# A change to a kernel

A Trainium2 kernel in raw Bass. Each change is traced through the code before it is run; then its result is given, and at the end why.

## The inputs

From the reference program:

~~~python
D_MODEL = 1024
BATCH = 1
SEQ = 1024
DEPTH = 1
POOL_WIDTH = D_MODEL // 2
POOL_WINDOWS = (2, 4, 8, 16)
POOL_GROUP = POOL_WIDTH // len(POOL_WINDOWS)
LRU_WIDTH = D_MODEL - POOL_WIDTH
LRU_HEADS = 8
LRU_HEAD_DIM = LRU_WIDTH // LRU_HEADS
CONV_WIDTH = 4
LRU_C = 8.0
MIX_WIDTH = POOL_WIDTH + LRU_WIDTH
IN_WIDTH = POOL_WIDTH + 2 * LRU_WIDTH
D_FF = ((8 * D_MODEL // 3 + 255) // 256) * 256
EPS = 1e-6
kernel_name = "hymba_pool_rglru_block"
_drawn_inputs = setup_inputs
def setup_inputs(seed: int = 0) -> dict:
    key = jax.random.key(seed)
    ks = jax.random.split(key, 24)
    f32 = jnp.float32
    def nrm(k, shape, fan_in):
        return jax.random.normal(k, shape, f32) * (fan_in ** -0.5)
    def gain(k, shape):
        return 1.0 + 0.05 * jax.random.normal(k, shape, f32)
    x = jax.random.normal(ks[0], (BATCH, SEQ, D_MODEL), f32)
    ln1_g = gain(ks[1], (DEPTH, D_MODEL))
    w_in = nrm(ks[2], (DEPTH, D_MODEL, IN_WIDTH), D_MODEL)
    pool_w = nrm(ks[3], (DEPTH, len(POOL_WINDOWS), POOL_GROUP, POOL_GROUP), POOL_GROUP)
    pool_scale = 1.0 + 0.1 * jax.random.normal(ks[4], (DEPTH, POOL_WIDTH), f32)
    conv_w = nrm(ks[5], (DEPTH, CONV_WIDTH, LRU_WIDTH), CONV_WIDTH)
    conv_b = 0.02 * jax.random.normal(ks[6], (DEPTH, LRU_WIDTH), f32)
    w_a = nrm(ks[7], (DEPTH, LRU_HEADS, LRU_HEAD_DIM, LRU_HEAD_DIM), LRU_HEAD_DIM)
    b_a = 0.02 * jax.random.normal(ks[8], (DEPTH, LRU_WIDTH), f32)
    w_i = nrm(ks[9], (DEPTH, LRU_HEADS, LRU_HEAD_DIM, LRU_HEAD_DIM), LRU_HEAD_DIM)
    b_i = 0.02 * jax.random.normal(ks[10], (DEPTH, LRU_WIDTH), f32)
    u = jax.random.uniform(ks[11], (DEPTH, LRU_WIDTH), f32, minval=0.9, maxval=0.999)
    s = u ** (1.0 / LRU_C)
    lam = jnp.log(s) - jnp.log1p(-s)
    gn_pool_g = gain(ks[12], (DEPTH, POOL_WIDTH))
    gn_lru_g = gain(ks[13], (DEPTH, LRU_WIDTH))
    w_out = nrm(ks[14], (DEPTH, MIX_WIDTH, D_MODEL), MIX_WIDTH)
    ln2_g = gain(ks[15], (DEPTH, D_MODEL))
    w_ffn_gate = nrm(ks[16], (DEPTH, D_MODEL, D_FF), D_MODEL)
    w_ffn_up = nrm(ks[17], (DEPTH, D_MODEL, D_FF), D_MODEL)
    w_ffn_down = nrm(ks[18], (DEPTH, D_FF, D_MODEL), D_FF)
    lnf_g = gain(ks[19], (D_MODEL,))
    return {"x": x, "ln1_g": ln1_g, "w_in": w_in, "pool_w": pool_w, "pool_scale": pool_scale,
            "conv_w": conv_w, "conv_b": conv_b, "w_a": w_a, "b_a": b_a, "w_i": w_i, "b_i": b_i,
            "lam": lam, "gn_pool_g": gn_pool_g, "gn_lru_g": gn_lru_g, "w_out": w_out,
            "ln2_g": ln2_g, "w_ffn_gate": w_ffn_gate, "w_ffn_up": w_ffn_up,
            "w_ffn_down": w_ffn_down, "lnf_g": lnf_g}
def setup_inputs(seed=0):
    import zlib
    import numpy as np
    out = dict(_drawn_inputs(seed))
    spreads = {}
    factors = {'b_a': 21.86, 'b_i': 8.0}
    for name, (base, spread) in spreads.items():
        noise = np.random.default_rng([zlib.crc32(name.encode()), seed]).standard_normal(out[name].shape)
        drawn = base * np.exp(spread * noise) if base else spread * noise
        out[name] = __import__('jax').numpy.asarray(drawn.astype(out[name].dtype))
    for name, factor in factors.items():
        out[name] = (out[name] * factor).astype(out[name].dtype)
    return out
~~~

## The kernel

This version passes the check below. Parts that the changes do not touch are left out, as marked.

~~~python
from contextlib import ExitStack
import concourse.bass as bass
from concourse import mybir
F32 = mybir.dt.float32
F32R = mybir.dt.float32r
ALU = mybir.AluOpType
AX = mybir.AxisListType
ACT = mybir.ActivationFunctionType
P = 128
KIB = 1024
def hymba_pool_rglru_block(nc, x, ln1_g, w_in, pool_w, pool_scale, conv_w, conv_b, w_a, b_a, w_i, b_i,
                           lam, gn_pool_g, gn_lru_g, w_out, ln2_g, w_gate, w_up, w_down, lnf_g, out):
    S, D = x.shape[1], x.shape[2]
    HALF = S // 2
    TT = S // P
    KT = D // P
    GW = pool_w.shape[1] * pool_w.shape[2]
    GT = GW // P
    TAPS = conv_w.shape[1]
# ... lines 20 to 25 left out
    WINDOWS = (2, 4, 8, 16)
    EPS = 1e-6
    LRU_C = 8.0
    COLS = list(range(GT, 2 * GT)) + list(range(GT)) + list(range(2 * GT, 3 * GT))
    NC_IN = len(COLS)
    POOL0, GATE0 = GT, 2 * GT
# ... lines 32 to 38 left out
    with ExitStack() as ctx:
        BASE = (nc.sbuf_base + 255) // 256 * 256
        ctx.enter_context(nc.sbuf_tensor("arena", [P, 207 * 256], F32))
        def at(name, kib, shape, dt=F32):
            return nc.alloc_sbuf_tensor_at(name, shape, dt, offset=BASE + int(kib * KIB))
        h = at("h", 0, [P, TT, D])
        nT_hi = at("nT_hi", 32, [P, KT, S], F32R)
        nT_lo = at("nT_lo", 64, [P, KT, S], F32R)
        w_raw = at("w_raw", 96, [P, 2, KT, P])
        w_hi = [at(f"w_hi{s}", 104 + 4 * s, [P, KT, P], F32R) for s in range(2)]
        w_lo = [at(f"w_lo{s}", 112 + 4 * s, [P, KT, P], F32R) for s in range(2)]
        xc = [at(f"xc{s}", 120 + 4 * s, [P, S]) for s in range(2)]
        w2_raw = at("w2_raw", 156.25, [P, KT, P])
        w2_hi = at("w2_hi", 160.25, [P, KT, P], F32R)
        w2_lo = at("w2_lo", 164.25, [P, KT, P], F32R)
        xs = [at(f"xs{t}", 168.25 + 4 * t, [P, D]) for t in range(4)]
        sumA = at("sumA", 128, [P, PAD + S])
        sumB = at("sumB", 132.125, [P, PAD + S])
        rg = at("rg", 136.25, [P, S])
        ig = at("ig", 140.25, [P, S])
# ... lines 59 to 65 stand in the diff
        wo_hi = [at("wo_hi0", 120, [P, GT, 512], F32R), at("wo_hi1", 136, [P, GT, 512], F32R), None,
                 at("wo_hi3", 184.25, [P, GT, 512], F32R)]
        wo_lo = [at("wo_lo0", 128, [P, GT, 512], F32R), at("wo_lo1", 144, [P, GT, 512], F32R)]
        wo_hi[2] = wo_hi[0]
        wo_lo3 = [at("wo_lo3_0", 192.25, [P, 2, 512], F32R), at("wo_lo3_1", 108, [P, 2, 512], F32R)]
        y0_hi = [at(f"y0_hi{m}", 104 + 2 * m if m < 2 else 32 + 2 * m, [P, GT, P], F32R) for m in range(TT)]
        y0_lo = [at(f"y0_lo{m}", 112 + 2 * m if m < 2 else 64 + 2 * m, [P, GT, P], F32R) for m in range(TT)]
        y1_hi = at("y1_hi", 152.25, [P, GT, S], F32R)
        y1_lo = at("y1_lo", 168.25, [P, GT, S], F32R)
        sq_scr = at("sq_scr", 196.25, [P, 512])
        pw_hi, pw_lo = at("pw_hi", 200.5, [P, GT, P], F32R), at("pw_lo", 188.25, [P, GT, P], F32R)
        pd_hi = [at(f"pd_hi{p}", (164.25, 160.25, 164.25, 148.25)[p], [P, S], F32R) for p in range(GT)]
        pd_lo = [at(f"pd_lo{s}", 120 + 4 * s, [P, S], F32R) for s in range(2)]
# ... lines 79 to 100 left out
        def part(base, first, tokens):
            return [base + 4 * (first + k) + 2 * tokens for k in range(KH)]
# ... lines 103 to 142 left out
        sp = at("sp", 205.5, [P, 8, GT])
# ... lines 144 to 152 left out
        psum = [ctx.enter_context(nc.psum_tensor(f"bank{b}", [P, 512], F32)) for b in range(8)]
        pj, pg, pt = psum[0:4], psum[4:6], psum[6:8]
# ... lines 155 to 157 left out
        rows_in, grow_in, small_in = sem("rows_in"), sem("grow_in"), sem("small_in")
# ... lines 159 to 162 left out
        turned_in = sem("turned_in")
# ... lines 164 to 172 left out
        zeroed = sem("zeroed")
# ... lines 174 to 182 left out
        exp_ok = sem("exp_ok")
        vec_ok = sem("vec_ok")
        g_col_ok = sem("g_col_ok")
        u_ok = sem("u_ok")
        u_first_ok = sem("u_first_ok")
        rb_ok = sem("rb_ok")
        gate_evac = sem("gate_evac")
# ... lines 190 to 204 left out
        dve_step = sem("dve_step")
        abs_ok, decay_ok = sem("abs_ok"), sem("decay_ok")
# ... lines 207 to 210 left out
        xc_ok = sem("xc_ok")
# ... lines 212 to 239 left out
        gates_ok = sem("gates_ok")
# ... lines 241 to 254 left out
        def v(name, j):
            return vec[:, VEC[name] + j:VEC[name] + j + 1]
        def f32(ap):
            return ap.bitcast(F32)
        def heads(b):
            return slice(b * HD, (b + 1) * HD)
        def cols(c):
            return slice(c * P, (c + 1) * P)
        def half(i):
            return slice(i * HALF, (i + 1) * HALF)
# ... lines 265 to 282 left out
        OPENS = ("M1", "M6", "M5")
# ... lines 284 to 329 left out
        D_QUAD = {"M6": (0, 1), "M2": (0, 0), "M7": (1, 1), "M5": (1, 1), "M4": (1, 0), "M3": (0, 1)}
        TAIL_K = range(NP - 4, NP)
        ADD_AT = {NP * (PRODUCTS.index(pr) + 1) + STEPS - 1 + m: (pr, m)
                  for pr in ("M6", "M2", "M7", "M5", "M4") for m in range(4)}
        KEEP_QUADS = ((0, 1), (1, 1), (1, 0))
        KEEP_AT = {NP + STEPS - 1: 1, NP + STEPS: 1, NP + STEPS + 1: 1, NP + STEPS + 2: 2, NP + STEPS + 3: 2,
                   NP + STEPS + 4: 2, NP + STEPS + 5: 2, NP + STEPS + 6: 1}
        FIN_ORDER = [4, 5, 6, 7, 0, 1, 2, 3]
        def quad(m, th, dh):
            return h[:, 4 * th + m, 512 * dh:512 * dh + 512]
        BATCHES = ((4, 6), (6, TT), (0, 4))
        NB = len(BATCHES)
        X_ORDER = ((6, 7, 4, 5, 0, 1, 2, 3), tuple(range(KT)))
        def xt_bank(i, k):
# ... lines 344 to 349 stand in the diff
            return (n + 4) % TT if n < TT else n
        UNITS = [(0, 0), (1, 0), (2, 0), (0, 1), (1, 1), (2, 1)] + [(c, i) for c in range(3, NC_IN) for i in range(2)]
        def position(c, i):
            return UNITS.index((c, i))
        def w_tiles(c):
            return (w2_raw[:], w2_hi[:], w2_lo[:]) if c == 2 else (w_raw[:, c % 2], w_hi[c % 2][:], w_lo[c % 2][:])
        def w_before(c):
            return {3: 1, 4: 0}[c] if c in (3, 4) else c - 2
        def w_count(c):
            return c + 2
        def w_loads(c):
            return len([j for j in range(c + 1) if j % 2 == c % 2 and j != 2])
        U_BY_ACT = [(c, i) for c in range(NC_IN) for i in range(2) if i == 1 or not POOL0 <= c < GATE0]
# ... lines 363 to 369 left out
        def _(sp_q):
# ... lines 371 to 387 left out
            load_w_in(1)
            load_x(4)
            load_x(5)
            load_w_in(2)
            load_x(6)
            load_x(7)
            for name, src in (("conv_w", conv_w[0].rearrange("t (j p) -> (t j) p", p=P)),
                              ("conv_b", conv_b.rearrange("o (j p) -> (o j) p", p=P)),
                              ("b_a", b_a.rearrange("o (j p) -> (o j) p", p=P)),
                              ("b_i", b_i.rearrange("o (j p) -> (o j) p", p=P)),
                              ("lam", lam.rearrange("o (j p) -> (o j) p", p=P)),
                              ("pool_scale", pool_scale.rearrange("o (j p) -> (o j) p", p=P)),
# ... lines 400 to 412 stand in the diff
                if j > 0:
                    sp_q.wait_ge(gates_ok, 4 * j)
                for b in range(2):
                    sp_q.dma_start(xc_turned[heads(b), :], xc[j % 2][heads(1 - b), :]).then_inc(turned_in, 16)
            for c in range(3, NC_IN):
                if c == 5:
                    turn(0)
                    turn(1)
                elif c in (7, 8):
                    turn(c - 5)
                load_w_in(c)
            for j, q in enumerate(WO_ORDER):
# ... lines 425 to 444 left out
            def put(p, name, src):
                sp_q.dma_start(hid_ops[p, H_STORE.index(name)], src).then_inc(hid_out, 16)
# ... lines 447 to 499 left out
        def _(pool):
            steps = 0
            def step(ins):
                nonlocal steps
                steps += 1
                ins.then_inc(zeroed, 1)
                pool.wait_ge(zeroed, steps)
            step(pool.memset(ident[:], 0.0))
            pool.affine_select(out=ident[:], in_=ident[:], compare_op=ALU.not_equal, fill=1.0, base=0,
                               pattern=[[-1, P]], channel_multiplier=1).then_inc(consts, 1)
            pool.memset(ones[:], 1.0).then_inc(consts, 1)
            pool.memset(ones_sq[:], 1.0).then_inc(consts, 1)
            for b in (*ub, sumA, sumB):
# ... lines 513 to 520 stand in the diff
                    pool.wait_ge(psq_ok, 2 * p + 2)
                    if p >= 2:
                        pool.wait_ge(ssum_ok, p - 1)
                    pool.tensor_tensor(ssum[0][:], ssum[0][:], ssq_next[:], ALU.add).then_inc(ssum_ok, 1)
            def add_lru_squares(g):
                pool.wait_ge(lsq_ok, g + 1)
                if g >= 2:
                    pool.wait_ge(ssum_ok, GT - 1 + g - 1)
                pool.tensor_tensor(ssum[1][:], ssum[1][:], ssq_next[:], ALU.add).then_inc(ssum_ok, 1)
            add_lru_squares(1)
            def nT_lo_a(m):
                pool.wait_ge(raw_ok, 2 * m + 1)
                pool.wait_ge(n_hi_ok, 2 * (TT + m) + 1)
# ... lines 534 to 558 left out
        def _(act):
# ... lines 560 to 573 left out
            def x_hi(i, k):
                act.wait_ge(xT_ok, x_count(i, k))
                act.activation(nT_hi[:, k, half(i)], xt_bank(i, k)[:], ACT.Copy, scale=g_col[:, k:k + 1])\
# ... lines 577 to 622 left out
            act.copy(vec[:, 0:NROWS], psum[3][:, 0:NROWS]).then_inc(vec_ok, 1)
# ... lines 624 to 626 left out
            act.copy(rb[:], pg[0][:]).then_inc(rb_ok, 1)
            act.wait_ge(abs_ok, 1)
            act.activation(sp[:, 1], sp[:, 0], ACT.Exp, scale=-1.0).then_inc(exp_ok, 1)
            def evacuate(c, i):
                u = position(c, i)
                act.wait_ge(proj_ok, u + 1)
                if i == 0 and c >= 2:
                    if c < POOL0 + 2:
                        act.wait_ge(xc_ok, c - 1)
                    elif c < GATE0 + 2:
                        act.wait_ge(d_ok, c - 1 - POOL0)
# ... lines 638 to 641 left out
                if c < POOL0:
                    if i == 0 and c == 0:
                        act.wait_ge(vec_ok, 1)
                    if i == 0 and c >= 2:
                        act.wait_ge(gates_ok, 4 * (c - 1))
# ... lines 647 to 652 left out
                    act.activation(xc[c % 2][:, half(i)], src_, ACT.Identity,
                                   bias=v("conv_b", c), scale=v("conv_w", (TAPS - 1) * GT + c)).then_inc(u_ok, 1)
                elif c < GATE0:
                    if i == 1:
                        act.copy(ub[c % 2][:, padded(i)], pj[u % 4][:]).then_inc(u_ok, 1)
                else:
                    src_ = ub[c % 2][:, padded(0)] if i == 0 else pj[u % 4][:]
                    act.activation(ub[c % 2][:, padded(i)], src_, ACT.Gelu_apprx_tanh).then_inc(u_ok, 1)
            def sigmoids(j, i):
                for g, (dst, bias) in enumerate(((rg[:], "b_a"), (ig_ring[j % 2], "b_i"))):
                    n = 4 * j + 2 * i + g
                    act.wait_ge(gates_ok, n + 1)
                    if i == 0 and g == 0 and j > 0:
# ... lines 666 to 672 stand in the diff
                    act.wait_ge(decay_ok, 2)
                if j > 0:
                    act.wait_ge(ix_ok, 2 * j)
                act.activation(t2, rg[:], ACT.Tanh, scale=sp[:, 6, j:j + 1]).then_inc(t2_ok, 1)
                if j > 0:
                    act.wait_ge(scan_ok, j)
                act.activation(ag[:], rg[:], ACT.Exp, scale=sp[:, 7, j:j + 1]).then_inc(a_ok, 1)
            def root(j):
                act.wait_ge(clamp_ok, j + 1)
                act.activation(t2, t2, ACT.Sqrt).then_inc(sqrt_ok, 1)
            def pool_squares(p):
                for i in range(2):
                    w = 2 * p + i
                    act.wait_ge(poolmm_ok, w + 1)
                    if w == 0:
                        act.wait_ge(a_ok, GT)
                    if w == 2:
                        act.wait_ge(scan_ok, GT)
                    if p >= 2 and i == 0:
                        act.wait_ge(ssum_ok, p - 1)
                    dst = ssum[0] if p == 0 else ssq_next
# ... lines 694 to 700 stand in the diff
                act.wait_ge(d_ok, p + 1)
                if p == 3:
                    act.wait_ge(scan_ok, GT)
                act.copy(pd_hi[p][:], xc[p % 2][:]).then_inc(pd_hi_ok, 1)
            def lru_squares(g):
                act.wait_ge(lmul_ok, g + 1)
                if g >= 1:
                    act.wait_ge(ssum_ok, GT - 1 + g - 1)
                dst = ssum[1] if g == 0 else ssq_next
                act.activation(dst[:], y[1][:, g, :], ACT.Square).then_inc(lsq_ok, 1)
            def split_wo(q):
                act.wait_ge(wo_in, 16 * (WO_ORDER.index(q) + 1))
# ... lines 713 to 726 left out
                    act.wait_ge(proj_ok, 2 * (NC_IN - 1))
                    act.wait_ge(pool_y, 2 * GT)
                if n == 2:
                    act.wait_ge(proj_ok, 2 * NC_IN)
                g, m = n // TT, n % TT
                if n == TT:
                    act.wait_ge(lru_y, GT)
                if g == 1:
                    act.wait_ge(ys_lo_ok, m + 1)
                act.copy(y_parts(g, m)[0], y[g][:, :, cols(m)]).then_inc(ys_hi_ok, 1)
            evacuate(0, 0)
            evacuate(0, 1)
# ... lines 739 to 745 stand in the diff
                    split_w(c + 2)
                    evacuate(c, 1)
                    sigmoids(GT - 1, 1)
                    pool_hi(0)
                    decay(GT - 1)
                    root(GT - 1)
                    continue
                if 1 <= c - 2 < GT:
# ... lines 754 to 759 stand in the diff
                if c < POOL0:
                    evacuate(c, 0)
                if 0 <= c - POOL0 - 2 < GT:
                    pool_squares(c - POOL0 - 2)
                if 0 <= c - POOL0 - 1 < GT:
                    pool_hi(c - POOL0 - 1)
                if c >= GATE0:
                    evacuate(c, 0)
                if c == NC_IN - 1:
                    y_hi_part(0)
                    y_hi_part(1)
                    group_sqrt(0)
                evacuate(c, 1)
                if c == POOL0:
# ... lines 774 to 992 left out
        def _(dve):
            steps = finished = 0
            def step(ins):
                nonlocal steps
                steps += 1
                ins.then_inc(dve_step, 1)
                dve.wait_ge(dve_step, steps)
            def rsqrt(var_, sd_, out_, tmp_, ready=None):
                step(dve.reciprocal(out_, sd_))
                if out_.shape[1] == 1:
                    step(dve.scalar_tensor_tensor(out=tmp_, in0=out_, scalar=var_, in1=out_, op0=ALU.mult, op1=ALU.mult))
                else:
                    step(dve.tensor_tensor(tmp_, out_, out_, ALU.mult))
                    step(dve.tensor_tensor(tmp_, tmp_, var_, ALU.mult))
                step(dve.tensor_scalar(tmp_, tmp_, -0.5, 1.5, ALU.mult, ALU.add))
                if ready is None:
                    step(dve.tensor_tensor(out_, out_, tmp_, ALU.mult))
# ... lines 1010 to 1014 left out
            def variance(lo, hi):
                dve.wait_ge(sq_ok, sq_pos(hi - 1) + 1)
                dve.tensor_scalar(var[:, lo:hi], ssq[:, lo:hi], 1.0 / D, EPS, ALU.mult, ALU.add).then_inc(var_ok, 1)
# ... lines 1018 to 1028 left out
            def x_lo(i, k):
                dve.wait_ge(n_hi_ok, x_count(i, k))
                dst = nT_hi[:, k, half(i)]
                dve.scalar_tensor_tensor(out=nT_lo[:, k, half(i)], in0=xt_bank(i, k)[:], scalar=g_col[:, k:k + 1],
                                         in1=f32(dst), op0=ALU.mult, op1=ALU.subtract).then_inc(n_lo_ok, 1)
            def x_scale(t):
                dve.tensor_scalar(xs[t - 4][:], h[:, t, :], rstd[:, t:t + 1], None, ALU.mult).then_inc(xs_ok, 1)
            def split_first(b):
                dve.wait_ge(w_hi_ok, 2 - b)
                k = slice(KH * b, KH * (b + 1))
                dve.tensor_tensor(w_lo[0][:, k], w_raw[:, 0, k], f32(w_hi[0][:, k]), ALU.subtract).then_inc(w_lo_ok, 1)
            def split_w(c):
                raw_, hi_, lo_ = w_tiles(c)
                dve.wait_ge(w_hi_ok, w_count(c))
                dve.tensor_tensor(lo_, raw_, f32(hi_), ALU.subtract).then_inc(w_lo_ok, 1)
            def first_half(c):
# ... lines 1045 to 1050 stand in the diff
            for k in X_ORDER[0][0:4]:
                x_lo(0, k)
            split_first(0)
            for k in X_ORDER[0][4:8]:
                x_lo(0, k)
            split_w(1)
            dve.wait_ge(consts, NCONST)
            variance(*BATCHES[0])
            norm_rsqrt(1, *BATCHES[0])
            x_scale(4)
            x_scale(5)
            split_w(2)
            variance(*BATCHES[1])
            norm_rsqrt(2, *BATCHES[1])
            x_scale(6)
            x_scale(7)
            variance(*BATCHES[2])
            x_lo(1, 0)
            x_lo(1, 1)
            norm_rsqrt(3, *BATCHES[2])
            x_lo(1, 2)
            for t in range(4):
                dve.tensor_scalar(diag[:, cols(t)], ident[:], rstd[:, t:t + 1], None, ALU.mult).then_inc(diag_ok, 1)
            for k in range(3, KT):
                x_lo(1, k)
            dve.wait_ge(vec_ok, 1)
            L0 = vec[:, VEC["lam"]:VEC["lam"] + GT]
            dve.scalar_tensor_tensor(out=sp[:, 0], in0=L0, scalar=-1.0, in1=L0, op0=ALU.mult, op1=ALU.max)\
# ... lines 1079 to 1101 stand in the diff
                for k in range(TAPS - 1):
                    off = PAD - (TAPS - 1) + k
                    ins = dve.scalar_tensor_tensor(out=xc[j % 2][:], in0=ub[j % 2][:, off:off + S],
                                                   scalar=v("conv_w", k * GT + j), in1=xc[j % 2][:],
                                                   op0=ALU.mult, op1=ALU.add)
                    if k < TAPS - 2:
                        step(ins)
                ins.then_inc(xc_ok, 1)
            def recur(j):
                dve.wait_ge(t2_ok, j + 1)
                dve.tensor_scalar(t2, t2, 0.0, None, ALU.max).then_inc(clamp_ok, 1)
                dve.wait_ge(gate_evac, 4 * j + 4)
                dve.tensor_tensor(ig_ring[j % 2], ig_ring[j % 2], xc[j % 2][:], ALU.mult).then_inc(ix_ok, 1)
# ... lines 1115 to 1117 left out
                step(dve.scalar_tensor_tensor(out=t2, in0=ag[:], scalar=1.0, in1=t2, op0=ALU.add, op1=ALU.mult))
# ... lines 1119 to 1121 left out
            def scan(j):
                b = ig_ring[j % 2]
                dve.wait_ge(ix_ok, 2 * j + 2)
                dve.tensor_tensor_scan(y[1][:, j, :], ag[:], b, 0.0, ALU.mult, ALU.add).then_inc(scan_ok, 1)
            def gate_input(j):
                dve.wait_ge(gate_evac, 4 * j + 4)
                dve.tensor_tensor(ig_ring[j % 2], ig_ring[j % 2], xc[j % 2][:], ALU.mult).then_inc(ix_ok, 1)
# ... lines 1129 to 1131 left out
            def scan_input(j):
                dve.wait_ge(sqrt_ok, j + 1)
                dve.wait_ge(a_ok, j + 1)
                step(dve.scalar_tensor_tensor(out=t2, in0=ag[:], scalar=1.0, in1=t2, op0=ALU.add, op1=ALU.mult))
# ... lines 1136 to 1141 left out
            def pool_lo(p):
                dve.wait_ge(pd_hi_ok, p + 1)
                dve.tensor_tensor(pd_lo[p % 2][:], xc[p % 2][:], f32(pd_hi[p][:]), ALU.subtract).then_inc(pd_lo_ok, 1)
            def window_mean(p):
                w, src = WINDOWS[p], ub[p % 2]
                dve.wait_ge(u_first_ok, POOL0 + p + 1)
                dve.wait_ge(u_ok, u_count(POOL0 + p))
# ... lines 1149 to 1151 left out
                late = src[:, PAD - w:PAD - w + S]
                if p == 0:
                    step(dve.tensor_tensor(cur[:, PAD:], src[:, PAD:], src[:, PAD - 1:PAD - 1 + S], ALU.add))
                else:
                    step(dve.tensor_tensor_scan(cur[:, PAD:], src[:, PAD:], late, 0.0, ALU.add, ALU.subtract))
                if p >= 2:
                    dve.wait_ge(poolmm_ok, 2 * (p - 1))
                d = xc[p % 2]
                step(dve.scalar_tensor_tensor(out=d[:], in0=cur[:, PAD:], scalar=1.0 / w, in1=src[:, PAD:],
                                              op0=ALU.mult, op1=ALU.subtract))
                step(dve.scalar_tensor_tensor(out=dfix[:], in0=invp[:], scalar=1.0 / w, in1=cur[:, PAD:2 * PAD],
                                              op0=ALU.max, op1=ALU.mult))
                dve.tensor_tensor(d[:, 0:PAD], dfix[:], src[:, PAD:2 * PAD], ALU.subtract).then_inc(d_ok, 1)
            def pool_output(p):
                for i in range(2):
                    w = 2 * p + i
                    dve.wait_ge(psq_ok, w + 1)
                    dve.tensor_scalar(y[0][:, p, half(i)], pg[w % 2][:], v("pool_scale", p), v("gn_pool", p),
# ... lines 1170 to 1186 left out
            def quadrant_matrices():
                for b in range(4):
                    dve.tensor_reduce(add_quads[:, 32 * b:32 * b + 32], ident[:].rearrange("p (q i) -> p i q", q=4),
                                      AX.X, ALU.add)
                for m in range(TT):
                    ins = dve.tensor_reduce(own[:, m], ident[:].rearrange("p (b i) -> p b i", b=4), AX.X, ALU.add)
                step(ins)
                step(dve.tensor_scalar(own[:], own[:], 1.0 / GW, None, ALU.mult))
            def quadrant_sums(g):
                dve.wait_ge(ssum_ok, (GT - 1) * (g + 1))
                dve.tensor_reduce(qsum[g][:], ssum[g][:].rearrange("p (n i) -> p n i", i=32), AX.X, ALU.add,
                                  apply_transpose=True).then_inc(qsum_ok, 1)
            def group_variance(g):
                dve.wait_ge(ss_ok, g + 1)
                step(dve.scalar_tensor_tensor(out=picked[:], in0=pt[g][:, 0:4 * TT].rearrange("p (m b) -> p m b", b=4),
                                              scalar=EPS * GW, in1=own[:], op0=ALU.add, op1=ALU.mult))
                dve.tensor_reduce(gvar[:, g * TT:(g + 1) * TT], picked[:], AX.X, ALU.add).then_inc(var_ok, 1)
            def group_rsqrt(g):
# ... lines 1205 to 1210 stand in the diff
                    pool_weights_lo()
                    pool_lo(0)
                    gate_input(GT - 1)
                    clamp(GT - 1)
                    window_mean(1)
                    split_w(c + 2)
                    first_half(c + 1)
                    pool_lo(1)
                    pool_output(0)
                    scan_input(GT - 1)
# ... lines 1221 to 1227 stand in the diff
                    quadrant_sums(0)
                if 0 <= c - 2 < GT:
                    recur(c - 2)
                    if c >= POOL0:
                        scan(c - 2)
                if c > POOL0 + 2:
                    if c - POOL0 - 2 < GT:
                        pool_output(c - POOL0 - 2)
                    if c - POOL0 - 1 < GT:
                        pool_lo(c - POOL0 - 1)
                if c < POOL0:
                    convolve(c)
# ... lines 1240 to 1247 stand in the diff
                        split_w(c + 2)
                    window_mean(c - POOL0)
                else:
                    if c == NC_IN - 1:
                        group_variance(0)
                        group_rsqrt(0)
                    gate_lru(c - GATE0)
                    if c > GATE0:
                        lru_gain(c - GATE0 - 1)
                if GATE0 <= c < NC_IN - 2:
                    split_w(c + 2)
                if c == NC_IN - 2:
                    split_wo(0)
            def add_projection(n):
                q, m = OUT[n]
                g, ch = q // 2, q % 2
                dst = h[:, m, ch * 512:(ch + 1) * 512]
                dve.wait_ge(op_ok, n + 1)
                dve.scalar_tensor_tensor(out=dst, in0=pj[n % 4][:], scalar=grstd[:, g * TT + m:g * TT + m + 1],
                                         in1=dst, op0=ALU.mult, op1=ALU.add).then_inc(op_evac, 1)
# ... lines 1268 to 1289 left out
            def t_sums(g):
                s1, s2 = t_part(g, 0), t_part(g, 1)
                dve.wait_ge(nlo_a_ok, 6 + 2 * g)
                dve.wait_ge(nlo_b_ok, 6 + 2 * g)
                dve.tensor_tensor(raw[0][:, :, s1], raw[0][:, :, s2], raw[0][:, :, s1], ALU.subtract).then_inc(t_ok, 1)
                dve.wait_ge(t_ok, 3 * g + 1)
                dve.tensor_tensor(raw[0][:, :, s2], raw[1][:, :, s2], raw[0][:, :, s2], ALU.subtract).then_inc(t_ok, 1)
                dve.tensor_tensor(raw[1][:, :, s2], raw[1][:, :, s2], raw[0][:, :, s1], ALU.subtract).then_inc(t_ok, 1)
            def t4_sums():
                dve.wait_ge(t_ok, 6)
                for g in range(2):
                    s1, s2 = t_part(g, 0), t_part(g, 1)
                    dve.tensor_tensor(raw[1][:, :, s1], raw[1][:, :, s1], raw[1][:, :, s2], ALU.subtract)\
# ... lines 1303 to 1309 left out
            def second_variance(m):
                n = TT + m
                dve.wait_ge(sq_half_ok, m + 1)
                dve.tensor_scalar(var_a[:, m:m + 1], ssq_a[:, m:m + 1], 1.0 / D, EPS, ALU.mult, ALU.add)\
# ... lines 1314 to 1316 left out
                dve.tensor_scalar(var[:, n:n + 1], ssq[:, n:n + 1], 1.0 / D, var_a[:, m:m + 1], ALU.mult, ALU.add)\
# ... lines 1318 to 1332 left out
            def weight_sums(f, names):
                g = gu_raw[f % 2]
                a11, a12, a21, a22 = g[:, 0, 0:KH], g[:, 0, KH:KT], g[:, 1, 0:KH], g[:, 1, KH:KT]
                if "S1" in names:
# ... lines 1337 to 1341 left out
                    dve.tensor_tensor(wsum["S1"][:], a21, a22, ALU.add).then_inc(wsum_ok, 1)
# ... lines 1343 to 1350 left out
            def hidden1(f):
# ... lines 1352 to 1358 left out
                dst = hid[f % 2][0][:]
                dve.tensor_tensor(dst, dst, up[:], ALU.mult).then_inc(hid1_ok, 1)
            def hidden2(f):
# ... lines 1362 to 1368 left out
                dst = hid[f % 2][1][:]
                dve.tensor_tensor(dst, dst, up[:], ALU.mult).then_inc(hid2_ok, 1)
            def hidden_sums(p):
# ... lines 1372 to 1376 left out
                dve.tensor_tensor(hsum["S1"][:], a21, a22, ALU.add).then_inc(hsum_ok, 1)
# ... lines 1378 to 1400 left out
            for f in range(1, FT):
# ... lines 1402 to 1404 left out
                dve.tensor_tensor(u2[:], y_bank[:], m1[:], ALU.add).then_inc(u2_ok, 1)
# ... lines 1406 to 1412 left out
                dve.tensor_tensor(u3[:], y_bank[:], m1[:], ALU.add).then_inc(u3_ok, 1)
# ... lines 1414 to 1417 left out
                dve.tensor_tensor(u3[:], z_bank[:], u3[:], ALU.add).then_inc(c22_ok, 1)
# ... lines 1419 to 1424 left out
                dve.tensor_tensor(m1[:], y_bank[:], m1[:], ALU.add).then_inc(c21_ok, 1)
# ... lines 1426 to 1433 left out
                dve.tensor_tensor(hid[f % 2][1][:], z_bank[:], u2[:], ALU.add).then_inc(c12_ok, 1)
# ... lines 1435 to 1438 left out
            def down_sum(name, k):
# ... lines 1440 to 1443 left out
                if name == "T2":
                    dve.wait_ge(d_lo_ok, k + 1)
                    dve.wait_ge(dsum_ok, dsum_count("T3", k))
                    dve.tensor_tensor(b11, b12, b11, ALU.add).then_inc(dsum_ok, 1)
# ... lines 1448 to 1456 left out
            def add_keep():
# ... lines 1458 to 1461 left out
                dve.tensor_tensor(quad(m, th, dh), psum[m][:], quad(m, th, dh), ALU.add).then_inc(keep_ok, 1)
            def add_down(pr, m):
                dst = quad(m, *D_QUAD[pr])
# ... lines 1465 to 1474 left out
                dve.tensor_tensor(dst, bank[:], dst, ALU.add).then_inc(d_evac, 1)
# ... lines 1476 to 1483 left out
            def last_variance(m):
# ... lines 1485 to 1487 left out
                dve.tensor_scalar(var[:, n:n + 1], ssq[:, n:n + 1], 1.0 / D, var_a[:, m:m + 1], ALU.mult, ALU.add)\
# ... lines 1489 to 1494 left out
            for s in range(NSTEP):
# ... lines 1496 to 1510 left out
                if s == 5 * NP + STEPS + 4:
                    dve.wait_ge(sq_a_ok, 4)
                    dve.tensor_scalar(var_a[:, 0:4], ssq_a[:, 0:4], 1.0 / D, EPS, ALU.mult, ALU.add).then_inc(var_a_ok, 1)
# ... lines 1514 to 1531 left out
        def _(pe):
            def three_pass(bank, pairs, between=()):
                n = len(pairs)
                for k, (s_hi, s_lo, m_hi, m_lo) in enumerate(pairs):
                    pe.matmul(bank, s_lo, m_hi, start=(k == 0), stop=False)
                    pe.matmul(bank, s_hi, m_lo, start=False, stop=False)
                    ins = pe.matmul(bank, s_hi, m_hi, start=False, stop=(k == n - 1))
                    if k in between:
                        between[k]()
                return ins
            def first_transposes(t):
                pe.wait_ge(x_in[t], 16)
                for k in X_ORDER[0]:
                    if t == 0 and k == 4:
                        pe.wait_ge(g_col_ok, 1)
                    ins = pe.transpose(xt_bank(0, k)[:, cols(t)], h[:, t, cols(k)], ident[:])
                    if t == 3:
                        ins.then_inc(xT_ok, 1)
            def second_transposes(t, ks):
                pe.wait_ge(xs_ok, t - 3)
                for k in ks:
                    if k >= 4 and t == 4:
                        pe.wait_ge(n_lo_ok, x_count(1, k - 3))
                    ins = pe.transpose(xt_bank(1, k)[:, cols(t - 4)], xs[t - 4][:, cols(k)], ident[:])
                    if t == TT - 1:
                        ins.then_inc(xT_ok, 1)
            def transposes(n, xs):
                pe.wait_ge(xs_ok, n - 3)
                for b in range(2):
# ... lines 1561 to 1564 left out
                    for k in range(4):
                        ins = pe.transpose(pt_of(n)[b][:, cols(k)], xs[n % 2][:, cols(4 * b + k)], ident[:])
                    ins.then_inc(xT_ok, 1)
            def project(c, i, between=()):
# ... lines 1569 to 1576 left out
                        pe.wait_ge(u_ok, u_count(c_))
                if (c, i) == (0, 1):
                    pe.wait_ge(vec_ok, 1)
                _, hi_, lo_ = w_tiles(c)
                for n, k in enumerate(X_ORDER[i]):
                    n_hi, n_lo = nT_hi[:, k, half(i)], nT_lo[:, k, half(i)]
                    if (c, i) == (0, 0) and n in (0, 4):
                        pe.wait_ge(w_lo_ok, 1 + n // 4)
                    if c == 0:
                        pe.wait_ge(n_lo_ok, x_count(i, k))
                    pe.matmul(pj[u % 4][:], hi_[:, k], n_lo, start=(n == 0), stop=False)
                    pe.matmul(pj[u % 4][:], lo_[:, k], n_hi, start=False, stop=False)
                    ins = pe.matmul(pj[u % 4][:], hi_[:, k], n_hi, start=False, stop=(n == KT - 1))
# ... lines 1590 to 1619 stand in the diff
            def pool_product(p):
                pe.wait_ge(pw_lo_ok, 1)
                pe.wait_ge(pd_lo_ok, p + 1)
                for i in range(2):
                    w = 2 * p + i
                    if p == 0:
                        pe.wait_ge(gate_evac, 4 * GT - 1 + i)
                    else:
                        pe.wait_ge(pool_y, w - 1)
                    three_pass(pg[w % 2][:], [(pw_hi[:, p], pw_lo[:, p], pd_hi[p][:, half(i)],
                                               pd_lo[p % 2][:, half(i)])]).then_inc(poolmm_ok, 1)
            def group_sums(g):
                pe.wait_ge(qsum_ok, g + 1)
                pe.matmul(pt[g][:, 0:4 * TT], add_quads[:], qsum[g][:], start=True, stop=True).then_inc(ss_ok, 1)
# ... lines 1634 to 1654 left out
                first_transposes(t)
            project(0, 0)
            project(1, 0)
            def first_ks(lo, hi):
                for t in range(4, TT):
                    second_transposes(t, range(lo, hi))
            def vector_rows():
                pe.wait_ge(rows_in, 16 * 8)
                pe.transpose(psum[3][:, 0:NROWS], vrows[0:NROWS, :], ident[0:NROWS, 0:NROWS]).then_inc(vT_ok, 1)
            project(2, 0, {1: vector_rows, 3: lambda: first_ks(0, 2), 5: lambda: first_ks(2, 4)})
            def broadcast_roots():
                pe.wait_ge(diag_ok, 4)
                pe.matmul(pg[0][:], ones_sq[:], diag[:], start=True, stop=True).then_inc(bcast_ok, 1)
# ... lines 1668 to 1674 stand in the diff
                if 1 <= c - 2 < GT:
                    quartered_gates(c - 2, 0)
                if 0 <= c - POOL0 - 2 < GT:
                    pool_product(c - POOL0 - 2)
# ... lines 1679 to 1684 stand in the diff
                project_out(n)
                if n == 4:
                    group_sums(1)
                q, m = OUT[n]
                if q == 2 and m >= 2:
                    transposes(TT + m - 2, xs2)
            def product(bank, pairs, opens, closes):
                n = len(pairs)
                for j, (s_hi, s_lo, m_hi, m_lo) in enumerate(pairs):
                    pe.matmul(bank, s_lo, m_hi, start=(opens and j == 0), stop=False, skip_group_check=True)
                    pe.matmul(bank, s_hi, m_lo, start=False, stop=False, skip_group_check=True)
                    ins = pe.matmul(bank, s_hi, m_hi, start=False, stop=(closes and j == n - 1),
                                    skip_group_check=True)
                return ins
            def b_block(name, k):
                if name[0] == "T":
                    tile, j, b, t = T_AT[name]
                    return tile[:, k, half(j)], T_lo[b][:, k, half(t)]
                kk, t = (int(name[1]) - 1) * KH + k, int(name[2]) - 1
                return nT_hi[:, kk, half(t)], nT_lo[:, kk, half(t)]
# ... lines 1705 to 1746 left out
            for t in range(2):
# ... lines 1748 to 1752 left out
                for w in range(2):
                    for kh in range(2):
# ... lines 1755 to 1761 left out
                        ins = product(psum[2 * t + w][:], [(*weight_tile(n, k), *b_block(f"B{kh + 1}{t + 1}", k))
                                                           for k in range(KH)], kh == 0, kh == 1)
                        if t == 1:
                            ins.then_inc(ent_ok, 1)
                    if t == 0:
                        ins.then_inc(f0_ok, 1)
# ... lines 1768 to 1774 left out
            for i, pr in enumerate(PRODUCTS):
                set_ = 4 if CHAIN[pr] == 1 else 0
                for k in range(NP):
# ... lines 1778 to 1782 left out
                    for m in range(4):
# ... lines 1784 to 1798 left out
                        ins = product(psum[set_ + m][:], [down_pair(s, m)], pr in OPENS and k == 0,
                                      pr in ("M2", "M4") and k == NP - 1)
                    ins.then_inc(step_ok, 1)
# ... lines 1802 to 1820 left out
~~~

## The check

Each version is built for the chip and then run in the instruction-level simulator with its race detector on. The run must end, and the outputs must be finite and agree with the reference within bounds. A version can fail by a data race, a semaphore race, a deadlock, NaN or inf, wrong values, a read of memory that it has not written, or a refusal by the build. The simulator fills memory that was never written with NaN and refuses most reads of bytes that still belong to an earlier tile.

## Change 1, to the kernel above

~~~diff
--- before.py
+++ after.py
@@ -59,7 +59,7 @@
         ag = at("ag", 144.25, [P, S])
         t2b = at("t2b", 148.25, [P, S])
         y = [at(f"y{g}", 152.25 + 16 * g, [P, GT, S]) for g in range(2)]
-        gate_w = [at(f"gate_w{g}", 184.25 + 2 * g, [P, GT, P]) for g in range(2)]
+        gate_w = at("gate_w", 184.25, [P, GT, P])
         xc_turned = at("xc_turned", 156.25, [P, S])
         pool_ws = at("pool_ws", 188.25, [P, GT, P])
         ub = [at(f"ub{s}", 190.25 + 4.125 * s, [P, PAD + S]) for s in range(2)]
@@ -344,6 +344,8 @@
             return psum[4 + k if k < 4 else ((2, 3, 0, 1), (5, 6, 7, 5))[i][k - 4]]
         def x_count(i, k):
             return KT * i + X_ORDER[i].index(k) + 1
+        def gate_bank(n):
+            return pt[n % 2] if n in (2, 3) else pg[n % 2]
         def pt_of(n):
             return psum[6:8]
         def sq_pos(n):
@@ -400,13 +402,10 @@
                               ("gn_pool", gn_pool_g.rearrange("o (j p) -> (o j) p", p=P)),
                               ("gn_lru", gn_lru_g.rearrange("o (j p) -> (o j) p", p=P))):
                 sp_q.dma_start(vrows[VEC[name]:VEC[name] + src.shape[0], :], src).then_inc(rows_in, 16)
-            sp_q.wait_ge(zeroed, 3)
             for g, wt in enumerate((w_a, w_i)):
                 blocks = wt[0].rearrange("(j b) c d -> b c j d", b=2)
                 for b in range(2):
-                    sp_q.dma_start(gate_w[g][heads(b), 0:1, heads(b)], blocks[b][:, 0:1]).then_inc(small_in, 16)
-                    sp_q.dma_start(gate_w[0][heads(g), 1:GT, heads(b)], blocks[b][:, 1:GT]).then_inc(small_in, 16)
-                    sp_q.dma_start(gate_w[1][heads(g), 1:2, heads(b)], blocks[b][:, 0:1]).then_inc(small_in, 16)
+                    sp_q.dma_start(gate_w[heads(g), :, heads(b)], blocks[b]).then_inc(small_in, 16)
             sp_q.dma_start(pool_ws[:], pool_w[0].rearrange("g c d -> c g d")).then_inc(small_in, 16)
             def turn(j):
                 sp_q.wait_ge(xc_ok, j + 1)
@@ -513,8 +512,6 @@
                 pool.memset(b[:, 0:PAD], 0.0).then_inc(consts, 1)
             for t in range(PAD):
                 pool.memset(invp[:, t:t + 1], 1.0 / (t + 1)).then_inc(consts, 1)
-            step(pool.memset(gate_w[0][:], 0.0))
-            step(pool.memset(gate_w[1][:], 0.0))
             for c in range(NC_IN):
                 p = c - POOL0 - 2
                 if 1 <= p < GT:
@@ -666,7 +663,7 @@
                         act.wait_ge(a_ok, j)
                     if i == 0 and g == 1 and j > 1:
                         act.wait_ge(scan_ok, j - 1)
-                    act.activation(dst[:, half(i)], pg[n % 2][:], ACT.Sigmoid, bias=v(bias, j)).then_inc(gate_evac, 1)
+                    act.activation(dst[:, half(i)], gate_bank(n)[:], ACT.Sigmoid, bias=v(bias, j)).then_inc(gate_evac, 1)
             def decay(j):
                 act.wait_ge(gate_evac, 4 * j + 4)
                 if j == 0:
@@ -694,7 +691,7 @@
                     act.activation(dst[:, half(i)], pg[w % 2][:], ACT.Square, scale=v("pool_scale", p))\
                         .then_inc(psq_ok, 1)
             def pool_weights_hi():
-                act.wait_ge(small_in, 16 * 13)
+                act.wait_ge(small_in, 16 * 5)
                 act.wait_ge(rb_ok, 1)
                 act.copy(pw_hi[:], pool_ws[:]).then_inc(pw_hi_ok, 1)
             def pool_hi(p):
@@ -739,7 +736,6 @@
             evacuate(1, 0)
             evacuate(1, 1)
             split_w(3)
-            sigmoids(0, 0)
             for c in range(2, NC_IN):
                 if c == POOL0 + 1:
                     sigmoids(GT - 1, 0)
@@ -754,6 +750,8 @@
                     sigmoids(c - 2, 0)
                 if 0 <= c - 2 < GT:
                     split_w(c + 2)
+                    if c == 2:
+                        sigmoids(0, 0)
                     sigmoids(c - 2, 1)
                     decay(c - 2)
                     root(c - 2)
@@ -1045,6 +1043,8 @@
                 u = position(c, 0)
                 dve.wait_ge(proj_ok, u + 1)
                 dve.wait_ge(rb_ok, 1)
+                if c == 2:
+                    dve.wait_ge(xc_ok, 1)
                 dve.tensor_tensor(ub[c % 2][:, padded(0)], pj[u % 4][:], rb[:], ALU.mult).then_inc(u_first_ok, 1)
             dve.wait_ge(g_col_ok, 1)
             split_first(1)
@@ -1079,23 +1079,27 @@
                 .then_inc(abs_ok, 1)
             first_half(0)
             first_half(1)
-            def softplus():
-                dve.wait_ge(vec_ok, 1)
+            sp_e, sp_1, sp_2, sp_acc, sp_pos = (sp[:, k] for k in range(1, 6))
+            def softplus_first():
+                dve.wait_ge(exp_ok, 1)
+                step(dve.tensor_scalar(sp_1, sp_e, 2.0, None, ALU.add))
+                step(dve.reciprocal(sp_1, sp_1))
+                step(dve.tensor_tensor(sp_1, sp_1, sp_e, ALU.mult))
+                step(dve.tensor_tensor(sp_2, sp_1, sp_1, ALU.mult))
+                step(dve.tensor_scalar(sp_acc, sp_2, 1.0 / 19, None, ALU.mult))
+                softplus_terms(17, 9)
+            def softplus_terms(first, last):
+                for k in range(first, last - 1, -2):
+                    step(dve.scalar_tensor_tensor(out=sp_acc, in0=sp_acc, scalar=1.0 / k, in1=sp_2,
+                                                  op0=ALU.add, op1=ALU.mult))
+            def softplus_last():
                 L = vec[:, VEC["lam"]:VEC["lam"] + GT]
-                dve.wait_ge(exp_ok, 1)
-                e, s1, s2, acc, pos = (sp[:, k] for k in range(1, 6))
-                step(dve.tensor_scalar(s1, e, 2.0, None, ALU.add))
-                step(dve.reciprocal(s1, s1))
-                step(dve.tensor_tensor(s1, s1, e, ALU.mult))
-                step(dve.tensor_tensor(s2, s1, s1, ALU.mult))
-                step(dve.tensor_scalar(acc, s2, 1.0 / 19, None, ALU.mult))
-                for k in range(17, 1, -2):
-                    step(dve.scalar_tensor_tensor(out=acc, in0=acc, scalar=1.0 / k, in1=s2, op0=ALU.add, op1=ALU.mult))
-                step(dve.scalar_tensor_tensor(out=acc, in0=acc, scalar=1.0, in1=s1, op0=ALU.add, op1=ALU.mult))
-                step(dve.tensor_scalar(pos, L, -1.0, 0.0, ALU.mult, ALU.max))
-                step(dve.scalar_tensor_tensor(out=acc, in0=acc, scalar=2.0, in1=pos, op0=ALU.mult, op1=ALU.add))
-                dve.tensor_scalar(sp[:, 6], acc, LRU_C / 2, None, ALU.mult).then_inc(decay_ok, 1)
-                dve.tensor_scalar(sp[:, 7], acc, -LRU_C, None, ALU.mult).then_inc(decay_ok, 1)
+                softplus_terms(7, 3)
+                step(dve.scalar_tensor_tensor(out=sp_acc, in0=sp_acc, scalar=1.0, in1=sp_1, op0=ALU.add, op1=ALU.mult))
+                step(dve.tensor_scalar(sp_pos, L, -1.0, 0.0, ALU.mult, ALU.max))
+                step(dve.scalar_tensor_tensor(out=sp_acc, in0=sp_acc, scalar=2.0, in1=sp_pos, op0=ALU.mult, op1=ALU.add))
+                dve.tensor_scalar(sp[:, 6], sp_acc, LRU_C / 2, None, ALU.mult).then_inc(decay_ok, 1)
+                dve.tensor_scalar(sp[:, 7], sp_acc, -LRU_C, None, ALU.mult).then_inc(decay_ok, 1)
             def convolve(j):
                 dve.wait_ge(u_first_ok, j + 1)
                 dve.wait_ge(u_ok, u_count(j))
@@ -1205,6 +1209,7 @@
                 dve.wait_ge(sd_ok, NB + g + 1)
                 t = slice(g * TT, (g + 1) * TT)
                 rsqrt(gvar[:, t], gsd[:, t], grstd[:, t], tmp[:, 0:TT])
+            softplus_first()
             for c in range(NC_IN):
                 if c == POOL0 + 1:
                     first_half(c)
@@ -1221,7 +1226,7 @@
                     scan(GT - 1)
                     split_w(c + 3)
                     continue
-                if c >= 2 and c != POOL0 + 2:
+                if c > 2 and c != POOL0 + 2:
                     first_half(c)
                 if c == NC_IN - 2:
                     quadrant_matrices()
@@ -1240,8 +1245,8 @@
                     if c >= 2:
                         scan(c - 2)
                     if c == 0:
-                        softplus()
-                    if c == 1:
+                        first_half(2)
+                        softplus_last()
                         split_w(3)
                 elif c < GATE0:
                     if c == GATE0 - 1:
@@ -1590,30 +1595,20 @@
                     if n in between:
                         between[n]()
                 ins.then_inc(proj_ok, 1)
-            def gates(j, i):
-                if i == 0:
-                    pe.wait_ge(xc_ok, j + 1)
-                for g in range(2):
-                    n = 4 * j + 2 * i + g
-                    if n >= 2:
-                        pe.wait_ge(gate_evac, n - 1)
-                    if n == 0:
-                        pe.wait_ge(vec_ok, 1)
-                        pe.wait_ge(rb_ok, 1)
-                        pe.wait_ge(small_in, 16 * 13)
-                    pe.matmul(pg[n % 2][:], gate_w[g][:, j], xc[j % 2][:, half(i)], start=True, stop=True)\
-                        .then_inc(gates_ok, 1)
             def quartered_gates(j, i):
                 n = 4 * j + 2 * i
                 if i == 0:
                     pe.wait_ge(xc_ok, j + 1)
-                pe.wait_ge(turned_in, 32 * (j + 1))
-                pe.wait_ge(gate_evac, n)
-                w = gate_w[0][:, j] if j > 0 else gate_w[1][:, 1]
+                    pe.wait_ge(turned_in, 32 * (j + 1))
+                if n == 0:
+                    pe.wait_ge(small_in, 16 * 5)
+                    pe.wait_ge(rb_ok, 1)
+                if j > 0:
+                    pe.wait_ge(gate_evac, n)
                 for b in range(2):
                     for g in range(2):
                         src = xc[j % 2] if b == g else xc_turned
-                        ins = pe.matmul(pg[g][heads(b), :], w[heads(g), heads(b)], src[heads(g), half(i)],
+                        ins = pe.matmul(gate_bank(n + g)[heads(b), :], gate_w[heads(g), j, heads(b)], src[heads(g), half(i)],
                                         start=True, stop=True)
                         if b == 1:
                             ins.then_inc(gates_ok, 1)
@@ -1668,7 +1663,6 @@
             project(0, 1, {0: lambda: first_ks(4, 5), 1: lambda: first_ks(5, 6), 2: lambda: first_ks(6, 7),
                            3: lambda: first_ks(7, 8), 4: broadcast_roots})
             project(1, 1)
-            gates(0, 0)
             for c in range(2, NC_IN):
                 if c > 2:
                     project(c, 0)
@@ -1679,6 +1673,8 @@
                 if c == NC_IN - 1:
                     group_sums(0)
                 project(c, 1)
+                if c == 2:
+                    quartered_gates(0, 0)
                 if 0 <= c - 2 < GT:
                     quartered_gates(c - 2, 1)
             for n in range(4 * TT):
~~~

### Trace

1. Hunks in order.
- `gate_w` becomes one tile `[P, GT, P]` at 184.25 instead of two.
- `gate_bank(n)` is new: n = 2, 3 go to `pt` (psum 6, 7), all others to `pg` (psum 4, 5).
- SP: the `zeroed` wait goes, and the gate DMAs shrink from 12 to 4.
- Pool: two `gate_w` memsets go.
- ACT: sigmoids read `gate_bank(n)`; the `small_in` wait becomes 16*5; `sigmoids(0, 0)` moves from before the loop to c = 2 after `split_w(4)`.
- DVE: `first_half(2)` gains an `xc_ok` wait and moves to c = 0; softplus is split in two; `split_w(3)` moves from c = 1 to c = 0.
- PE: `gates` is removed; `quartered_gates` serves j = 0, i = 0 too, with changed waits, after `project(2, 1)`.

2. Does anything read unwritten bytes of `gate_w`? LRU_HEADS = 8, so a head is 64 wide and GT = 4. `blocks[b]` is [64, 4, 64] and goes to `gate_w[heads(g), :, heads(b)]`. The four (g, b) pairs cover 128 partitions × 4 × 128 exactly, so the removed zeros were not needed. The tile takes 2 KiB, 184.25 to 186.25, where `gate_w[0]` stood. The old memset touched that region with no wait, so an unguarded DMA is no earlier a writer. No byte is left unwritten.

3. `small_in`: 4 gate DMAs plus `pool_ws` make 5, and both printed waits say `16 * 5`. That is the full total, so no partial DMA count can satisfy it. On Pool, `zeroed` now ends at 1, from the `ident` memset, whose own wait is for 1. The printed SP wait for 3 went with the memsets.

4. Are the products right? For b == g, `xc` on partitions `heads(g)` holds head block b. For b != g, `turn` writes `xc_turned[heads(g)]` from `xc[heads(1 - g)]`, which is block b. The stationary `gate_w[heads(g), j, heads(b)]` is gate g, block b, and the output lands on `heads(b)`. With b = 0, 1 the gate's 128 rows are full. Stationary and moving start on the same partition, and both are F32. Closed.

5. Could two row tiles write one PSUM bank together, which the Trainium skill's PSUM page forbids? Row tile g writes only bank `gate_bank(n + g)`: n = 0 gives 4 for g = 0 and 5 for g = 1; n = 2 gives 6 and 7. The two b writes into one bank are different column tiles, in different quadrants, so each `start=True` clears only its own quadrants. No conflict.

6. Are banks 4 to 7 free at j = 0? `xt_bank(1, k)` used 4, 5, 6, 7 and then 5, 6, 7, 5. Their readers are `x_hi` and `x_lo`; `x_lo` waits `n_hi_ok`. `project(0, 1)` on PE waits `n_lo_ok` up to `x_count(1, 7)` = 16, so all those reads are over before `quartered_gates(0, 0)`. Bank 4 was then written by `broadcast_roots` and read by the `rb` copy; `pe.wait_ge(rb_ok, 1)` remains for n == 0. The dropped `vec_ok` wait has a twin at `(c, i) == (0, 1)` on PE.

7. Does skipping `gate_evac` for j = 0 expose an unread bank? n = 0, 1 use 4, 5 and n = 2, 3 use 6, 7, so nothing is reused. At j = 1, n = 4 waits for 4 evacuations, releasing all four banks; n = 6 waits for 6, covering n = 4, 5. At j = 3, n = 14 waits 14. `pool_product(0)` waits 15 and 16, matching n = 14 in pg[0] and n = 15 in pg[1]. `pt` is next used by `group_sums(0)` at the last c, long after the wait for 4.

8. `gates_ok` still gains 2 per call, from the b == 1 matmuls. The bank for g = 0 has both halves once its b = 1 matmul ends, as matmuls complete in program order. The sigmoids wait n + 1: 1, 2, 3, 4 for j = 0. `turn(1)` waits 4 and `evacuate(2, 0)` waits `4 * (c - 1)` = 4. Both stay right.

9. `turned_in` is now waited only at i == 0, for 32(j + 1). The i == 1 call follows on the same queue. `turn(1)` needs `gates_ok` 4, so `xc_turned` is not overwritten before both j = 0 calls finish. It shares bytes with `w2_raw`, whose readers precede `xc_ok` 1: DVE's `split_w(2)` comes before `convolve(0)`, and it waited for ACT's high part.

10. Is there a cycle at c = 2? ACT blocks in `sigmoids(0, 0)` until PE runs `quartered_gates(0, 0)` after `project(2, 1)`. Unit 5 uses pj[1], last held by unit 1 = (1, 0), already served by `first_half(1)` and `evacuate(1, 0)`. The gates need `turned_in` 32; SP reaches `turn(0)` after `load_w_in(3)` and `(4)`, whose raw slots last held tiles 1 and 0. `load_w_in`'s own waits are left out, but the old `quartered_gates(0, 1)` stood behind those same two loads and the same `turn(0)`. Then `evacuate(2, 0)` needs `gates_ok` 4, which PE gives before `project(3, 0)`. `split_w(4)` ahead of the sigmoids targets tile 0, whose last project is (0, 1). No cycle.

11. `first_half(2)` at c = 0 writes `ub[0]`, which `convolve(0)` has just read. `dve.wait_ge(xc_ok, 1)` waits for its last instruction, and earlier taps were stepped. ACT's work for column 0 is covered by `convolve(0)` waiting `u_ok, u_count(0)`; the body of `u_count` is left out. It reads pj[2], unit 2, under `proj_ok` 3. `u_first_ok` stays in column order 1, 2, 3, and `c > 2` prevents a second run. The later `first_half` calls for 3, 4, 5 and 6 are unchanged.

12. DVE `split_w(3)` at c = 0 waits `w_hi_ok` 5. ACT's `split_w(3)` follows `evacuate(1, 1)`, which needs unit 4 and `first_half(1)`, both independent of later DVE work. ACT needs nothing from `convolve(1)` before that. The `w_lo` order remains two halves, 1, 2, 3, so count 5 still means tile 3. Does DVE deadlock? No link returns.

13. Softplus: `softplus_terms(17, 9)` runs 17, 15, 13, 11, 9 and `(7, 3)` runs 7, 5, 3: the same eight terms as `range(17, 1, -2)`. The generator unpacks sp[:, 1] to sp[:, 5], as before. `exp_ok` is waited; `vec_ok` was waited earlier on DVE. Every dependent op is stepped, and `first_half(2)` does not touch `sp`. `decay_ok` reaches 2 before DVE's `recur(0)`, while ACT's `decay(0)` waits for it; no cycle.

14. `evacuate(2, 0)` also overwrites `xc[0]`, which DVE reads in `recur(0)`. Its guard is in left-out lines, but the order of that pair is not altered: `first_half(2)` preceded `recur(0)` before too.

15. Nothing found survives. The riskiest new access is the j = 0 write into psum 6 and 7 without a `gate_evac` wait; the `n_lo_ok` waits in `project(0, 1)` close it. The early `ub[0]` write is closed by `xc_ok`. The forecast is that the version passes, with some doubt left for hidden lines.

Verdict before the run: it passes the check (chance of passing: 90 in 100).

### Result

The version passed the check. It also gave the right result on a Trainium2 chip.

## Why change 1 passed

A near version failed with a data race:

~~~text
RaceCondition: Single-core race (core 0)
WRITE(ub0_77) without proper synchronization with prior op READ(ub0_77) which is DVE instruction #62, but this WRITE is only synchronized with DVE instructions through #61.
[cut]
~~~

From that version to this one:

~~~diff
--- before.py
+++ after.py
@@ -1044,4 +1044,6 @@
                 dve.wait_ge(proj_ok, u + 1)
                 dve.wait_ge(rb_ok, 1)
+                if c == 2:
+                    dve.wait_ge(xc_ok, 1)
                 dve.tensor_tensor(ub[c % 2][:, padded(0)], pj[u % 4][:], rb[:], ALU.mult).then_inc(u_first_ok, 1)
             dve.wait_ge(g_col_ok, 1)
~~~

The most exposed spot is `first_half(2)`, now issued at c = 0 directly behind `convolve(0)`. Both use `ub[0]`. The three taps read `ub[j % 2][:, off:off + S]`; taps k = 0 and 1 go through `step`, while the last only does `ins.then_inc(xc_ok, 1)` with no wait. `first_half(2)` then writes `ub[0][:, padded(0)]`.

`if c == 2: dve.wait_ge(xc_ok, 1)` closes this: at that point only `convolve(0)` has incremented `xc_ok`, so the value 1 means that its last tap has finished.

The near version lacks just these two lines. Its message names a write to `ub0_77` ordered with DVE only through #61, against a read that is DVE #62. The message names neither by source line, but the read is the last tap and the write `first_half(2)`: the two added lines only make `first_half(2)` wait for that tap, and with them the race is gone.

Before the change, stepped `softplus` work and the stepped taps of `convolve(1)` stood between the two, so waits on later DVE instructions covered the read.

The deciding rule comes from the message: same-engine program order did not count as synchronisation. The Trainium skill's VectorE page measures a stale same-engine read after a write, not this write after a read; no chip run of the near version is shown.

The new gate writes hold too: banks 4 to 7 are drained, through `n_lo_ok` and `rb_ok`.

The trace in hindsight. The forecast was right. Step 11 decided it: it saw that earlier taps were stepped, the last was not, and that `xc_ok` waits for that one. Recounted and agreeing: 12 gate DMAs to 4, `small_in` 5, `x_count(1, 7)` = 16, `gate_evac` 15 and 16, `w_hi_ok` 5, eight softplus terms.

Steps 10, 11, 12 and 14 rested partly on left-out lines: the `load_w_in` waits, the `u_count` body, what `evacuate(1, 1)` needs, and the guard on `xc[0]`. The passing run settles these for this program. Step 15 ranked psum 6 and 7 as riskiest; the near run instead shows the `ub[0]` write failing without its wait.

To carry over. When a Vector write is moved up next to the last read of the same buffer on that engine, check whether that last read's own semaphore is waited on, since work that used to stand between may have carried the wait.
